# A change to a kernel

A Trainium2 kernel in Tile. Each change is traced through the code before it is run; then its result is given, and at the end why.

## The inputs

From the reference program:

~~~python
D_MODEL = 2048
BATCH = 1
SEQ = 256
DEPTH = 2
MLA_HEADS = 8
MLA_Q_LORA = 512
MLA_KV_LORA = 512
MLA_NOPE = 128
MLA_ROPE = 64
MLA_V = 128
MLA_QK = MLA_NOPE + MLA_ROPE
MLSTM_HEADS = 4
MLSTM_DK = 128
MLSTM_DV = 256
MLSTM_CHUNK = 128
CONV_WIDTH = 4
FORGET_BIAS = 3.0
DIL_HEADS = 16
DIL_HEAD_DIM = 128
DIL_PATTERNS = ((128, 1), (512, 4), (2048, 16))
DIL_BLOCK = 128
Q_BLOCK = 128
D_FF = 4 * D_MODEL
ROPE_THETA = 10000.0
NORM_EPS = 1e-6
N_EVEN = (DEPTH + 1) // 2
N_ODD = DEPTH // 2
EVEN_SPLIT_SIZES = (MLA_Q_LORA, MLA_KV_LORA, MLA_ROPE, 2 * MLSTM_HEADS * MLSTM_DK,
                    MLSTM_HEADS * MLSTM_DV, MLSTM_HEADS, MLSTM_HEADS, MLSTM_HEADS * MLSTM_DV)
EVEN_IN = sum(EVEN_SPLIT_SIZES)
EVEN_MIX = MLA_HEADS * MLA_V + MLSTM_HEADS * MLSTM_DV
ODD_MIX = DIL_HEADS * DIL_HEAD_DIM
kernel_name = 'hybrid_mla_mlstm_dilated_trunk'
_drawn_inputs = setup_inputs
def setup_inputs(seed: int = 0) -> dict:
    key = jax.random.key(seed)
    ks = jax.random.split(key, 18)
    f32 = jnp.float32
    res = (2 * DEPTH) ** -0.5
    def dense(k, shape, fan_in, gain=1.0):
        return jax.random.normal(k, shape, f32) * (gain * fan_in ** -0.5)
    def norm_gain(k, shape):
        return 1.0 + 0.05 * jax.random.normal(k, shape, f32)
    return {
        'x': jax.random.normal(ks[0], (BATCH, SEQ, D_MODEL), f32),
        'norm_mix': norm_gain(ks[1], (DEPTH, D_MODEL)),
        'norm_mlp': norm_gain(ks[2], (DEPTH, D_MODEL)),
        'ev_w_in': dense(ks[3], (N_EVEN, D_MODEL, EVEN_IN), D_MODEL),
        'mla_q_norm': norm_gain(ks[4], (N_EVEN, MLA_Q_LORA)),
        'mla_w_uq': dense(ks[5], (N_EVEN, MLA_Q_LORA, MLA_HEADS * MLA_QK), MLA_Q_LORA),
        'mla_kv_norm': norm_gain(ks[6], (N_EVEN, MLA_KV_LORA)),
        'mla_w_ukv': dense(ks[7], (N_EVEN, MLA_KV_LORA, MLA_HEADS * (MLA_NOPE + MLA_V)), MLA_KV_LORA),
        'mlstm_conv_w': dense(ks[8], (N_EVEN, CONV_WIDTH, 2 * MLSTM_HEADS * MLSTM_DK), CONV_WIDTH),
        'mlstm_conv_b': 0.01 * jax.random.normal(ks[9], (N_EVEN, 2 * MLSTM_HEADS * MLSTM_DK), f32),
        'mlstm_b_i': 0.1 * jax.random.normal(ks[10], (N_EVEN, MLSTM_HEADS), f32),
        'mlstm_b_f': FORGET_BIAS + 0.1 * jax.random.normal(ks[11], (N_EVEN, MLSTM_HEADS), f32),
        'ev_w_out': dense(ks[12], (N_EVEN, EVEN_MIX, D_MODEL), EVEN_MIX, res),
        'od_w_qkv': dense(ks[13], (N_ODD, D_MODEL, 3 * ODD_MIX), D_MODEL),
        'od_w_out': dense(ks[14], (N_ODD, ODD_MIX, D_MODEL), ODD_MIX, res),
        'mlp_w1': dense(ks[15], (DEPTH, D_MODEL, D_FF), D_MODEL),
        'mlp_w2': dense(ks[16], (DEPTH, D_FF, D_MODEL), D_FF, res),
        'norm_final': norm_gain(ks[17], (D_MODEL,)),
    }
def setup_inputs(seed=0):
    import zlib
    import numpy as np
    out = dict(_drawn_inputs(seed))
    spreads = {}
    factors = {'norm_mix': 4.209,
     'mla_q_norm': 8.0,
     'mla_kv_norm': 8.0,
     'mlstm_conv_b': 200.0,
     'mlstm_b_i': 24.712,
     'mlstm_b_f': 64.0}
    for name, (base, spread) in spreads.items():
        noise = np.random.default_rng([zlib.crc32(name.encode()), seed]).standard_normal(out[name].shape)
        drawn = base * np.exp(spread * noise) if base else spread * noise
        out[name] = __import__('jax').numpy.asarray(drawn.astype(out[name].dtype))
    for name, factor in factors.items():
        out[name] = (out[name] * factor).astype(out[name].dtype)
    return out
~~~

## The kernel

This version passes the check below. Parts that the changes do not touch are left out, as marked.

~~~python
from contextlib import ExitStack
import numpy as np
import concourse.bass as bass
import concourse.tile as tile
from concourse import mybir
from concourse._compat import with_exitstack
F32 = mybir.dt.float32
FR = mybir.dt.float32r
AF = mybir.ActivationFunctionType
OP = mybir.AluOpType
P = 128
S = 256
NB = 2
D = 2048
KD = D // P
FF = 8192
NQ = 4
SEVEN = 6
EPS = 1e-6
BIG = -3.0e38
MLA_SCALE = 192 ** -0.5
DIL_SCALE = 128 ** -0.5
ML_SCALE = 128 ** -0.5
THETA = 10000.0
def _shape_constants():
    f = np.float32
    r = np.arange(P)
    ident = np.eye(P, dtype=f)
    cum = (r[:, None] <= r[None, :]).astype(f)
    tri = np.where(r[None, :] <= r[:, None], 0.0, BIG).astype(f)
    zero = np.zeros((P, P), f)
    causal = np.concatenate([tri, zero, tri], 1)
    causal_t = np.concatenate([tri.T, zero, tri.T], 1)
    def log_count(d):
        c = ((d >= 0) & (d <= 128)).astype(int) + ((d >= 0) & (d % 4 == 0)) + ((d >= 0) & (d % 16 == 0))
        return np.where(c > 0, np.log(np.maximum(c, 1)) / DIL_SCALE, BIG).astype(f)
    d0 = r[:, None] - r[None, :]
    dil = np.concatenate([log_count(d0), log_count(d0 + P), log_count(d0)], 1)
    def angles(dim):
        half = dim // 2
        inv = f(THETA) ** (-np.arange(half, dtype=f) * f(2.0) / f(dim))
        ang = np.arange(S, dtype=f)[:, None] * inv[None, :].astype(f)
        return np.cos(ang), np.sin(ang)
    def by_token(t):
        return t.reshape(NB, P, -1).transpose(1, 0, 2).reshape(P, -1)
    cos, sin = angles(64)
    c64, s64 = by_token(np.concatenate([cos, cos], 1)), by_token(np.concatenate([-sin, sin], 1))
    qc, qs = np.concatenate([cos.T] * 4, 0), np.concatenate([sin.T, sin.T, -sin.T, -sin.T], 0)
    cos, sin = angles(128)
    oc, os_ = np.concatenate([cos.T, cos.T], 0), np.concatenate([sin.T, -sin.T], 0)
    first = np.concatenate([ident, cum], 1)
    even = np.concatenate([causal, causal_t, c64, s64, qc, qs], 1)
    odd = np.concatenate([dil, oc, os_], 1)
    return tuple(np.ascontiguousarray(t, dtype=f) for t in (first, even, odd))
@with_exitstack
def trunk(ctx: ExitStack, tc: tile.TileContext, plan, a, c_first, c_even, c_odd, out):
    nc = tc.nc
    const = ctx.enter_context(tc.tile_pool(name="const", bufs=1))
    xpool = ctx.enter_context(tc.tile_pool(name="xpool", bufs=1))
    tpool = ctx.enter_context(tc.tile_pool(name="tpool", bufs=1))
    wpool = ctx.enter_context(tc.tile_pool(name="wpool", bufs=1))
    pacc = ctx.enter_context(tc.tile_pool(name="pacc", bufs=1, space=bass.MemoryType.PSUM))
    pmis = ctx.enter_context(tc.tile_pool(name="pmis", bufs=4, space=bass.MemoryType.PSUM))
    n_t = [0]
    def t_tile():
        n_t[0] += 1
        return tpool.tile([P, 2, S], FR, name=f"T{n_t[0]}", tag="T", bufs=16)
    mpool = [None]
    def m_tile():
        n_t[0] += 1
        return mpool[0].tile([P, 2, S], FR, name=f"M{n_t[0]}", tag="M", bufs=17)
    n_a = [0]
    def acc(name, bank=None):
        if bank is None:
            bank = n_a[0] % 4
            n_a[0] += 1
        return pacc.tile([P, 512], F32, name=name, tag=f"acc{bank}", bufs=1)
    def mis(name):
        return pmis.tile([P, 512], F32, name=name, tag="mis")
    n_w = [0]
    def weights(w, k0, kt, c0, n):
        name, layer, row = w
        stream, tiles = plan[name, layer]
        ranges = c0 if isinstance(c0, tuple) else ((c0, n),)
        raw = load(w, [(k0 + k, c, m) for k in range(kt) for c, m in ranges], (kt, n))
        return halves(raw)
    def load(w, blocks, shape, pool=wpool, tag="raw", bufs=4):
        name, layer, row = w
        stream, tiles = plan[name, layer]
        at = sum(m for t in tiles for _, _, m in t) * P
        tiles.append([(row + k * P, c, m) for k, c, m in blocks])
        kt, n = shape
        n_w[0] += 1
        raw = pool.tile([P, kt, n], F32, name=f"wr{n_w[0]}", tag=tag, bufs=bufs)
        nc.sync.dma_start(raw, stream[at:at + P * kt * n].rearrange("(p k n) -> p k n", k=kt, n=n))
        return raw
    def halves(raw, pool=None, tag="", bufs=4):
        n_w[0] += 1
        hi = (pool or wpool).tile(list(raw.shape), FR, name=f"wh{n_w[0]}", tag=f"hi{tag}", bufs=bufs)
        lo = (pool or wpool).tile(list(raw.shape), FR, name=f"wl{n_w[0]}", tag=f"lo{tag}", bufs=bufs)
        nc.scalar.activation(hi, raw, AF.Copy)
        nc.vector.tensor_tensor(lo, raw, hi.bitcast(F32), OP.subtract)
        return hi, lo
    def mm_tokens(accs, n, T, hi, lo, first, last):
        for b in range(NB):
            mm_three(accs[b][:, :n], operand(T, b), (hi, lo), first, last)
    def operand(T, b):
        if isinstance(T, tuple):
            pt, j = T
            i = (1 + b) if j == 0 else 3 * b
            return pt[:, 0, i, :], pt[:, 1, i, :]
        return T[:, 0, b * P:(b + 1) * P], T[:, 1, b * P:(b + 1) * P]
    def mm_three(ac, stat, mov, first, last):
        (xh, xl), (hi, lo) = stat, mov
        nc.tensor.matmul(ac, xh, hi, start=first, stop=False)
        nc.tensor.matmul(ac, xh, lo, start=False, stop=False)
        nc.tensor.matmul(ac, xl, hi, start=False, stop=last)
    def mm_feats(acs, Ts, hi, lo, first, last):
        n, F = len(Ts), len(acs)
        for j in range(n):
            for f in range(F):
                nc.tensor.matmul(acs[f], hi[:, j, f * P:(f + 1) * P], Ts[j].rearrange("p a t -> p (a t)"),
                                 start=first and j == 0, stop=False)
        for f in range(F):
            for j in range(n):
                nc.tensor.matmul(acs[f][:, :S], lo[:, j, f * P:(f + 1) * P], Ts[j][:, 0, :],
                                 start=False, stop=last and j == n - 1)
    def steps_tokens(Ts, w, c0, n, evac, kt=2, order=None, name="a", split_first=False):
        order = list(order if order is not None else range(len(Ts)))
        box = {}
        groups = [order[i:i + kt] for i in range(0, len(order), kt)]
        if split_first:
            groups[:1] = [[k] for k in groups[0]]
        def make(gi, g):
            def go():
                if gi == 0:
                    box["a"] = [acc(f"{name}{b}") for b in range(NB)]
                hi, lo = weights(w, g[0], len(g), c0, n)
                for j, k in enumerate(g):
                    mm_tokens(box["a"], n, Ts[k], hi[:, j, :], lo[:, j, :],
                              gi == 0 and j == 0, gi == len(groups) - 1 and j == len(g) - 1)
                if gi == len(groups) - 1:
                    evac(box["a"])
            return go
        return [make(gi, g) for gi, g in enumerate(groups)]
    def steps_seven(pool, H, pairs, w, c, early, late, name="y", hold=()):
        box = {}
        rest = [k for k in range(len(H) // 2) if k not in pairs and k not in hold]
        def seven(k):
            first, last = k == pairs[0], k == pairs[-1]
            end = last and not rest
            t = {}
            def product(ac, i, h, l, j, last):
                pt = H[2 * k][0]
                mm_three(ac, (pt[:, 0, i, :], pt[:, 1, i, :]), (h[:, j, :], l[:, j, :]), first, last)
            def go_a():
                if first:
                    box["m"] = {i: mis(f"{name}m{i}") for i in (1, 5, 7, 6)}
                m = box["m"]
                r0 = load(w, [(2 * k, c, 512), (2 * k + 1, c + 512, 512)], (2, 512))
                r1 = load(w, [(2 * k, c + 512, 512), (2 * k + 1, c, 512)], (2, 512), pool, "rb", 1)
                n_w[0] += 1
                ta = pool.tile([P, 2, 512], F32, name=f"ta{n_w[0]}", tag="ta", bufs=1)
                tb = pool.tile([P, 2, 512], F32, name=f"tb{n_w[0]}", tag="tb", bufs=1)
                nc.vector.tensor_tensor(ta, r0, r1[:, 0:1, :].to_broadcast([P, 2, 512]), OP.add)
                nc.vector.tensor_tensor(tb[:, 0, :], ta[:, 0, :], r0[:, 1, :], OP.add)
                nc.vector.tensor_tensor(tb[:, 1, :], tb[:, 0, :], r1[:, 1, :], OP.add)
                t[0] = h0, l0 = halves(r0)
                t[3] = halves(r1[:, 1:2, :])
                h1, l1 = halves(ta, pool, "t", 3)
                t[2] = halves(tb, pool, "t", 3)
                product(m[1], 1, h0, l0, 0, last)
                product(m[5], 5, h1, l1, 0, last)
                product(m[7], 4, h1, l1, 1, last)
            def go_b():
                if first:
                    box["c"] = {i: acc(f"{name}c{i[0]}{i[1]}", n) for n, i in enumerate(((1, 0), (0, 1), (0, 0)))}
                m, cc = box["m"], box["c"]
                product(m[6], 6, *t[2], 0, last)
                product(cc[1, 0], 3, *t[2], 1, end)
                product(cc[0, 1], 7, *t[0], 1, end)
                product(cc[0, 0], 0, *t[3], 0, end)
                if last:
                    early(m[1], m[5], m[6], m[7])
            return [go_a, go_b]
        def eight(k, j):
            def go():
                cc = box["c"]
                if k == rest[0] and j == 1:
                    cc[1, 1] = acc(f"{name}c11", 3)
                hi, lo = weights(w, 2 * k, 2, c + 512 * j, 512)
                for i in range(2):
                    for b in range(NB):
                        mm_three(cc[b, j], operand(H[2 * k + i], b), (hi[:, i, :], lo[:, i, :]),
                                 (b, j) == (1, 1) and k == rest[0] and i == 0,
                                 not hold and k == rest[-1] and i == 1)
                if k == rest[-1] and j == 1:
                    late(cc)
            return go
        return [seven(k) for k in pairs], [[eight(k, j) for j in range(2)] for k in rest]
    def steps_feats(Ts, w, c0, evac, n=256, name="f", kt=4, bank=None):
        box = {}
        groups = [range(i, i + kt) for i in range(0, len(Ts), kt)]
        def make(gi, g):
            def go():
                if gi == 0:
                    box["a"] = [acc(f"{name}{f}", bank) for f in range(n // P)]
                hi, lo = weights(w, g[0], kt, c0, n)
                mm_feats(box["a"], [Ts[k] for k in g], hi, lo, gi == 0, gi == len(groups) - 1)
                if gi == len(groups) - 1:
                    for f in range(n // P):
                        evac(f, box["a"][f])
            return go
        return [make(gi, g) for gi, g in enumerate(groups)]
    def both(pool, out, ac, name):
        t = pool.tile([P, S], F32, name=f"bt_{name}", tag="bt", bufs=2)
        nc.scalar.activation(t, ac[:, S:], AF.Copy)
        nc.vector.tensor_add(out, ac[:, :S], t)
    def rotate(pool, out, y, cos, sin, name):
        u = pool.tile([P, S], F32, name=f"ro_{name}", tag="ro", bufs=2)
        nc.vector.tensor_mul(out, y, cos)
        for i in range(2):
            src = slice(64 - 64 * i, 128 - 64 * i)
            nc.vector.tensor_mul(u[64 * i:64 * i + 64, :], y[src, :], sin[src, :])
        nc.vector.tensor_add(out, out, u)
    def split_to(T, src, scale=None):
        if scale is None:
            nc.scalar.activation(T[:, 0, :], src, AF.Copy)
            nc.vector.tensor_tensor(T[:, 1, :], src, T[:, 0, :].bitcast(F32), OP.subtract)
        else:
            nc.scalar.activation(T[:, 0, :], src, AF.Copy, scale=scale)
            nc.vector.scalar_tensor_tensor(T[:, 1, :], src, scale, T[:, 0, :].bitcast(F32),
                                           OP.mult, OP.subtract)
    x = [[xpool.tile([P, 512], F32, name=f"x{b}{c}") for c in range(4)] for b in range(NB)]
    cols = const.tile([P, 120], F32, name="cols")
    nc.scalar.dma_start(cols, a["vectors"])
    first = const.tile([P, 2 * P], F32, name="first")
    ident, cum = first[:, :P], first[:, P:]
    gates_b = cols[:, 112:120]
    def col(name, i):
        j = _COLUMN[name] + i
        return cols[:, j:j + 1]
    neg_half = const.tile([P, 8], F32, name="neg_half")
    nc.vector.memset(neg_half, -0.5)
    ones = const.tile([P, P], F32, name="ones")
    nc.vector.memset(ones, 1.0)
    junk = const.tile([P, 512], F32, name="junk")
    nc.scalar.activation(junk[:, 0:8], neg_half, AF.Square)
    class Norm:
        def __init__(self, gain, base, name):
            self.gain, self.base, self.name = gain, base, name
            self.ss = const.tile([P, NB, 4], F32, name=f"ss_{name}", tag="ss", bufs=2)
            self.var = const.tile([P, NB], F32, name=f"var_{name}", tag="var", bufs=2)
            self.T = [None] * KD
        def stats(self, c):
            for b in range(NB):
                nc.scalar.activation(junk, x[b][c], AF.Square, accum_out=self.ss[:, b, c:c + 1])
        def load(self, ks):
            n, g, j0 = len(ks), ks[0] // 2, ks[0] % 2
            raw = x[g % 2][g // 2].rearrange("p (j t) -> p j t", j=2)[:, j0:j0 + n, :]
            nc.sync.dma_start(raw, a["x_t"][g, :, j0:j0 + n, :])
            for j, k in enumerate(ks):
                self.T[k] = t_tile()
                split_to(self.T[k], raw[:, j, :], col(self.gain, self.base + k))
        def turn(self, c):
            for h in range(2):
                ps = mis(f"nt_{self.name}{c}{h}")
                for f in range(2):
                    for b in range(NB):
                        o = h * 256 + f * P
                        nc.tensor.transpose(ps[:, f * S + b * P:f * S + (b + 1) * P],
                                            x[b][c][:, o:o + P], ident)
                for f in range(2):
                    k = c * 4 + h * 2 + f
                    self.T[k] = t_tile()
                    split_to(self.T[k], ps[:, f * S:(f + 1) * S], col(self.gain, self.base + k))
        def close(self):
            s = const.tile([P, NB], F32, name=f"s_{self.name}", tag="s_sum", bufs=2)
            nc.vector.tensor_reduce(s, self.ss, mybir.AxisListType.X, OP.add)
            nc.vector.tensor_scalar(self.var, s, 1.0 / D, EPS, OP.mult, OP.add)
        def rstd(self):
            r = const.tile([P, NB], F32, name=f"rstd_{self.name}", tag="rstd", bufs=2)
            nc.gpsimd.tensor_tensor(r, self.var, neg_half[:, :NB], OP.pow)
            return r
        def inv_var(self):
            r = const.tile([P, NB], F32, name=f"iv_{self.name}", tag="rstd", bufs=2)
            nc.vector.reciprocal(r, self.var)
            return r
    def attn_scores(pool, ps, mask, scale, name):
        s = pool.tile([P, 384], F32, name=f"s_{name}", tag="s", bufs=2)
        m = pool.tile([P, 6], F32, name=f"m_{name}", tag="m", bufs=3)
        for b, (lo, hi) in enumerate(((0, P), (P, 384))):
            nc.vector.tensor_tensor_reduce(s[:, lo:hi], ps[:, lo:hi], mask[:, lo:hi], 1.0, -3.4e38,
                                           OP.add, OP.max, m[:, b:b + 1])
        nc.vector.tensor_scalar(m[:, 2:4], m[:, 0:2], -scale, None, OP.mult)
        return s, m
    def attn_probs(pool, s, m, scale, name):
        p = s
        r = pool.tile([P, 2], F32, name=f"r_{name}", tag="r", bufs=3)
        for b, (lo, hi) in enumerate(((0, P), (P, 384))):
            nc.scalar.activation(p[:, lo:hi], s[:, lo:hi], AF.Exp, bias=m[:, 2 + b:3 + b], scale=scale,
                                 accum_out=m[:, 4 + b:5 + b])
        nc.vector.reciprocal(r, m[:, 4:6])
        for b, (lo, hi) in enumerate(((0, P), (P, 384))):
            nc.vector.tensor_scalar(p[:, lo:hi], p[:, lo:hi], r[:, b:b + 1], None, OP.mult)
        return p
    def attn_turn(pool, p, name):
        ps = mis(f"pt_{name}")
        nc.tensor.transpose(ps[:, 0:P], p[:, 0:P], ident)
        nc.tensor.transpose(ps[:, P:2 * P], p[:, P:2 * P], ident)
        nc.tensor.transpose(ps[:, 2 * P:384], p[:, 2 * P:384], ident)
        pT = pool.tile([P, 384], F32, name=f"pT_{name}", tag="pT", bufs=2)
        nc.scalar.activation(pT, ps[:, :384], AF.Copy)
        return pT
    def attn_out(pT, v0, v1, name):
        ps = mis(f"po_{name}")
        nc.tensor.matmul(ps[:, 0:S], v0, pT[:, 0:S], start=True, stop=False)
        nc.tensor.matmul(ps[:, P:S], v1, pT[:, S:384], start=False, stop=True)
        T = m_tile()
        split_to(T, ps[:, 0:S])
        return T
    def token_row(pool, column, name):
        ps = mis(name)
        for b in range(NB):
            nc.tensor.transpose(ps[:, b * P:(b + 1) * P], column[:, b:b + 1].to_broadcast([P, P]), ident)
        r = pool.tile([P, S], F32, name=f"{name}_s")
        nc.vector.tensor_copy(r, ps[:, :S])
        return r
    def run(*streams):
        for st in streams:
            for go in st:
                go()
    def weave(main, side):
        done = 0
        for i, go in enumerate(main):
            go()
            want = (i + 1) * len(side) // max(1, len(main))
            while done < want:
                side[done]()
                done += 1
        for go in side[done:]:
            go()
    def woven(main, side):
        done = 0
        for i, go in enumerate(main):
            want = -(-(i + 1) * len(side) // len(main))
            run(side[done:want])
            done = want
            go()
    class Late:
        def __init__(self, mix):
            self.mix = mix
        def __len__(self):
            return len(self.mix)
        def __getitem__(self, k):
            return self.mix[k]
    def even_layer(norm):
        w_in, w_uq, w_ukv, w_out = ((n, 0, 0) for n in ("ev_w_in", "mla_w_uq", "mla_w_ukv", "ev_w_out"))
        st = ExitStack()
        mpool[0] = st.enter_context(tc.tile_pool(name="ev_mix", bufs=1))
        big = st.enter_context(tc.tile_pool(name="ev_big", bufs=1))
        sm = st.enter_context(tc.tile_pool(name="ev_small", bufs=1))
        even_c = sm.tile([P, 1536], F32, name="even_c")
# ... lines 364 to 367 left out
        X = Late(norm.T)
        R = {}
        cn = big.tile([P, NB, 1088], F32, name="cn", tag="big")
        css = sm.tile([P, 4], F32, name="css")
        def evac_c(c0, n):
            def go(ac):
                for b in range(NB):
                    nc.scalar.activation(cn[:, b, c0:c0 + n], ac[b][:, :n], AF.Copy, scale=R["rstd"][:, b:b + 1])
            return go
        cT = {}
        def latents():
# ... lines 379 to 382 left out
            cv = sm.tile([P, 4], F32, name="cv")
            nc.vector.tensor_scalar(cv, css, 1.0 / 512, EPS, OP.mult, OP.add)
            cr = sm.tile([P, 4], F32, name="cr")
# ... lines 386 to 390 left out
            t = sm.tile([P, NB, 64], F32, name="krt")
            u = sm.tile([P, NB, 64], F32, name="kru")
# ... lines 393 to 396 left out
            kr = sm.tile([P, NB, 2, P], F32, name="kr")
# ... lines 398 to 403 left out
        def latents_turn():
            for j, name in enumerate(("mla_q_norm", "mla_kv_norm")):
                cT[j] = []
                for h in range(2):
# ... lines 408 to 412 left out
                    for f in range(2):
                        T = m_tile()
# ... lines 415 to 420 left out
            krT = sm.tile([P, 2 * S], F32, name="krT_s")
            nc.vector.tensor_copy(krT, ps)
            R["krT"] = krT
        gt = sm.tile([P, NB, 8], F32, name="gt")
        og = big.tile([P, NB, 1024], F32, name="og")
        def evac_r(i, n):
            def go(ac):
                for b in range(NB):
                    r = R["rstd"][:, b:b + 1]
                    if i == 0:
                        nc.scalar.activation(gt[:, b, :], ac[b][:, 0:8], AF.Copy, scale=r)
                        nc.scalar.activation(og[:, b, 0:n - 8], ac[b][:, 8:n], AF.Copy, scale=r)
                    else:
                        o = i * 344 - 8
                        nc.scalar.activation(og[:, b, o:o + n], ac[b][:, :n], AF.Copy, scale=r)
            return go
        def out_gate():
            for b in range(NB):
                nc.scalar.activation(og[:, b, :], og[:, b, :], AF.Sigmoid)
        def gates():
            gb = sm.tile([P, NB, 8], F32, name="gb")
# ... lines 442 to 444 left out
            l = sm.tile([P, NB, 4], F32, name="lfa")
# ... lines 446 to 448 left out
            mn = sm.tile([P, NB, 4], F32, name="lfm")
            nc.vector.tensor_scalar(mn, f, 0.0, None, OP.min)
            lf = sm.tile([P, NB, 4], F32, name="lf")
# ... lines 452 to 457 left out
            bc = sm.tile([P, NB, 4], F32, name="bc")
            nc.vector.tensor_copy(bc[:, 0], ps[:, 0:4])
            nc.vector.tensor_copy(bc[:, 1], ps1[:, 0:4])
            am = sm.tile([P, NB, 4], F32, name="am")
            nc.vector.tensor_sub(am, gb[:, :, 0:4], bc)
            R["b"], R["a"] = bc, am
        def rows(src, h, name):
            ps = mis(name)
            for b in range(NB):
                nc.tensor.transpose(ps[:, b * P:(b + 1) * P], src[:, b, h:h + 1].to_broadcast([P, P]), ident)
            return ps
        mx = sm.tile([P, NB, 4], F32, name="mx")
        def maxima(h):
            def go():
                ps = rows(R["a"], h, f"ar{h}")
                j = sm.tile([P, 384], F32, name=f"arj{h}", tag="s", bufs=2)
                nc.vector.tensor_tensor_reduce(j[:, 0:P], ps[:, 0:P], causal[:, 0:P], 1.0, -3.4e38,
                                               OP.add, OP.max, mx[:, 0, h:h + 1])
                nc.vector.tensor_tensor_reduce(j[:, P:384], ps[:, 0:S], causal[:, P:384], 1.0, -3.4e38,
                                               OP.add, OP.max, mx[:, 1, h:h + 1])
            return go
        def maxima_end():
            nc.vector.tensor_scalar(mx, mx, 0.0, None, OP.max)
            t = sm.tile([P, NB, 4], F32, name="mrow")
            nc.vector.tensor_add(t, mx, R["b"])
            e = sm.tile([P, NB, 4], F32, name="emr")
            nc.scalar.activation(e, t, AF.Exp, scale=-1.0)
            R["emr"] = e
        E = {}
        def decay(h):
            def go():
                ps = rows(mx, h, f"mr{h}")
                e = big.tile([P, 384], F32, name=f"E{h}", tag="E", bufs=4)
                nc.vector.tensor_sub(e[:, 0:S], causal_t[:, 0:S], ps[:, 0:S])
                nc.vector.tensor_sub(e[:, S:384], causal_t[:, S:384], ps[:, P:S])
                nc.scalar.activation(e[:, 0:S], e[:, 0:S], AF.Exp, bias=R["a"][:, 0, h:h + 1])
                nc.scalar.activation(e[:, S:384], e[:, S:384], AF.Exp, bias=R["a"][:, 1, h:h + 1])
                E[h] = e
            return go
        QK = {}
        pads = []
        def evac_qk(c):
            def go(f, ac):
                i = c * 2 + f
                t = sm.tile([P, S], F32, name=f"qt{i}", tag="w", bufs=6)
                both(sm, t, ac, f"c{i}")
                m = sm.tile([P, S + 3], F32, name=f"qm{i}", tag="w", bufs=6)
                nc.vector.memset(m[:, 0:3], 0.0)
                nc.vector.tensor_mul(m[:, 3:], t, R["rrow"])
                y = sm.tile([P, S], F32, name=f"qy{i}", tag="w", bufs=6)
# ... lines 508 to 512 left out
                g = sm.tile([P, S], F32, name=f"qg{i}", tag="w", bufs=6)
                nc.scalar.activation(g, y, AF.Sigmoid)
                q = big.tile([P, S], F32, name=f"QK{i}", tag="QK", bufs=8)
# ... lines 516 to 518 left out
        def ml_scores(h):
            def go():
                ps = mis(f"ms{h}")
                q, k = QK[h], QK[4 + h]
                nc.tensor.matmul(ps[:, 0:S], k[:, 0:P], q, start=True, stop=True)
                nc.tensor.matmul(ps[:, S:384], k[:, P:S], q[:, P:S], start=True, stop=True)
                nc.vector.scalar_tensor_tensor(E[h], ps[:, 0:384], ML_SCALE, E[h], OP.mult, OP.mult)
            return go
        def v_ones():
            R["va"] = va = big.tile([P, NB, 4, 258], F32, name="va", tag="big")
            for b in range(NB):
                nc.vector.memset(va[:, b, :, 256:258], 1.0)
        def evac_v(c):
            def go(ac):
                va = R["va"]
                for b in range(NB):
                    nc.scalar.activation(va[:, b, 2 * c:2 * c + 2, 0:256],
                                         ac[b].rearrange("p (h d) -> p h d", h=2), AF.Copy,
                                         scale=R["rstd"][:, b:b + 1])
            return go
        mix = [None] * 16
        HM = {}
        def ml_out(h):
            def go():
                va = R["va"]
                for b in range(NB):
# ... lines 545 to 551 left out
                    dn = sm.tile([P, 2], F32, name=f"dn{h}{b}", tag="dn", bufs=3)
# ... lines 553 to 556 left out
                    hm = sm.tile([P, S], F32, name=f"hm{h}{b}", tag="w", bufs=6)
# ... lines 558 to 561 left out
        def ml_turn(h):
            def go():
                ps = mis(f"mt{h}")
                for f in range(2):
                    for b in range(NB):
                        nc.tensor.transpose(ps[:, f * S + b * P:f * S + (b + 1) * P],
                                            HM[h, b][:, f * P:(f + 1) * P], ident)
                for f in range(2):
                    T = m_tile()
                    split_to(T, ps[:, f * S:(f + 1) * S])
                    mix[8 + 2 * h + f] = T
            return go
        QT, KT, QR, V = {}, {}, {}, {}
        def pair(p):
            def evac_qn(f, ac):
                if f == 0:
                    QT[p] = sm.tile([P, 512], F32, name=f"QT{p}", tag="QT", bufs=2)
                both(sm, QT[p][:, f * S:(f + 1) * S], ac, f"qn{p}{f}")
            def evac_k(f, ac):
                if f == 0:
                    KT[p] = sm.tile([P, 512], F32, name=f"KT{p}", tag="KT", bufs=2)
                both(sm, KT[p][:, f * S:(f + 1) * S], ac, f"k{p}{f}")
            def evac_qr(f, ac):
                y = sm.tile([P, S], F32, name=f"qr{p}", tag="w", bufs=6)
                both(sm, y, ac, f"qr{p}")
                QR[p] = sm.tile([P, S], F32, name=f"QR{p}", tag="QR", bufs=2)
                rotate(sm, QR[p], y, rope_c, rope_s, f"qr{p}")
            def evac_v(ac):
                V[p] = sm.tile([P, NB, 256], F32, name=f"V{p}", tag="V", bufs=2)
                for b in range(NB):
                    nc.scalar.activation(V[p][:, b, :], ac[b][:, :256], AF.Copy)
# ... lines 593 to 601 left out
        AT = {}
        def at_a(h):
            def go():
                p, i = h // 2, h % 2
                ps = mis(f"as{h}")
                q, k = QT[p][:, i * S:(i + 1) * S], KT[p][:, i * S:(i + 1) * S]
                qr, kr = QR[p], R["krT"][:, i * S:(i + 1) * S]
                for lo, qs, n in ((0, slice(0, P), P), (P, slice(P, S), S)):
                    nc.tensor.matmul(ps[:, lo:lo + n], q[:, qs], k[:, 0:n], start=True, stop=False)
                    nc.tensor.matmul(ps[:, lo:lo + n], qr[:, qs], kr[:, 0:n], start=False, stop=True)
                s, m = attn_scores(sm, ps, causal, MLA_SCALE, f"a{h}")
                AT[h] = attn_probs(sm, s, m, MLA_SCALE, f"a{h}")
            return go
        def at_b(h):
            def go():
                AT[h] = attn_turn(sm, AT[h], f"a{h}")
            return go
        def at_c(h):
            def go():
                p, i = h // 2, h % 2
                mix[h] = attn_out(AT[h], V[p][:, 0, i * P:(i + 1) * P], V[p][:, 1, i * P:(i + 1) * P], f"a{h}")
            return go
        def chunk_c(i):
            c0 = 364 * i
            n = min(364, 1088 - c0)
            return steps_tokens(X, w_in, c0, n, evac_c(c0, n), name="c")
        def chunk_r(i):
            return steps_tokens(X, w_in, 3136 + 344 * i, 344, evac_r(i, 344), name="r")
        def chunk_qk(c):
            return steps_feats(X, w_in, 1088 + 256 * c, evac_qk(c), name="qk")
        def chunk_v(c):
            return steps_tokens(X, w_in, 2112 + 512 * c, 512, evac_v(c), name="v")
        held = []
        start = steps_tokens(X, w_in, 0, 364, held.append, name="c", split_first=True)
        for i, go in enumerate(start):
            norm.load([i] if i < 2 else [2 * i - 2, 2 * i - 1])
            go()
        nxt = chunk_c(1)
        for g in range(KD // 2):
            if g < 4:
                for b in range(NB):
                    nc.sync.dma_start(x[b][g], a["x"][0, b * P:(b + 1) * P, g * 512:(g + 1) * 512])
                norm.stats(g)
            elif g == 5:
                nc.sync.dma_start(first, c_first)
                nc.sync.dma_start(even_c, c_even)
                norm.close()
                R["rstd"] = norm.rstd()
                evac_c(0, 364)(held[0])
            nxt[g]()
        run(chunk_c(2))
        weave(chunk_r(0), [latents, latents_turn, lambda: R.update(rrow=token_row(sm, R["rstd"], "rrow"))])
        weave(pair(0), [gates])
        weave(chunk_r(1), [maxima(h) for h in range(4)] + [maxima_end])
        weave(chunk_r(2), [at_a(0), decay(0), at_b(0), at_a(1), decay(1), at_c(0), at_b(1), decay(2), at_c(1), decay(3)])
        run(pair(1))
        weave(chunk_qk(0), [at_a(2), out_gate, at_b(2)])
        weave(chunk_qk(1), [at_a(3), at_c(2), at_b(3), at_c(3)])
        run(pair(2))
        weave(chunk_qk(2), [at_a(4), at_b(4)])
        weave(chunk_qk(3), [v_ones, at_a(5), at_c(4), at_b(5), at_c(5)])
        run(pair(3))
        weave(chunk_v(0), [ml_scores(0), at_a(6), ml_scores(1), at_b(6), ml_scores(2), at_c(6)])
        weave(chunk_v(1), [at_a(7), ml_out(0), ml_turn(0), at_b(7), ml_out(1), ml_scores(3), at_c(7), ml_turn(1)])
        def evac_out(c):
            def go(ac):
                for b in range(NB):
                    nc.vector.tensor_add(x[b][c], ac[b], x[b][c])
            return go
        return mix, w_out, evac_out, [ml_out(2), ml_out(3), ml_turn(2), ml_turn(3)], st
    def odd_layer(norm):
        w_qkv, w_out = ("od_w_qkv", 0, 0), ("od_w_out", 0, 0)
        st = ExitStack()
        mpool[0] = st.enter_context(tc.tile_pool(name="od_mix", bufs=1))
        sm = st.enter_context(tc.tile_pool(name="od_small", bufs=1))
        odd_c = sm.tile([P, 896], F32, name="odd_c")
        nc.gpsimd.dma_start(odd_c, c_odd)
        dil = odd_c[:, 0:384]
        X = Late(norm.T)
        norm.close()
        rstd = norm.rstd()
        N = {}
        rope = []
        def tables():
            row = token_row(sm, rstd, "orow")
            for i in range(2):
                t = sm.tile([P, S], F32, name=f"orope{i}")
                nc.vector.tensor_mul(t, odd_c[:, 384 + i * S:384 + (i + 1) * S], row)
                rope.append(t)
        def evac_qk(g, w, j):
            def go(f, ac):
                if f == 0:
                    N["T" + w, g, j] = sm.tile([P, 512], F32, name=f"T{w}{g}{j}", tag="T" + w, bufs=3)
                y = sm.tile([P, S], F32, name=f"y{w}{g}{j}{f}", tag="y", bufs=2)
                both(sm, y, ac, f"{w}{g}{j}{f}")
                rotate(sm, N["T" + w, g, j][:, f * S:(f + 1) * S], y, rope[0], rope[1], f"{w}{g}{j}{f}")
            return go
        def evac_v(g):
            def go(ac):
                v = sm.tile([P, NB, 512], F32, name=f"v{g}", tag="v", bufs=2)
                for b in range(NB):
                    nc.scalar.activation(v[:, b, :], ac[b], AF.Copy, scale=rstd[:, b:b + 1])
                N["v", g] = v
            return go
        mix = [None] * 16
        AT = {}
        def at_a(h):
            def go():
                g, i = h // 4, h % 4
                sl = (i % 2) * S
                q, k = N["Tq", g, i // 2][:, sl:sl + S], N["Tk", g, i // 2][:, sl:sl + S]
                ps = mis(f"os{h}")
                nc.tensor.matmul(ps[:, 0:P], q[:, 0:P], k[:, 0:P], start=True, stop=True)
                nc.tensor.matmul(ps[:, P:384], q[:, P:S], k, start=True, stop=True)
                s, m = attn_scores(sm, ps, dil, DIL_SCALE, f"o{h}")
                AT[h] = attn_probs(sm, s, m, DIL_SCALE, f"o{h}")
            return go
        def at_b(h):
            def go():
                AT[h] = attn_turn(sm, AT[h], f"o{h}")
            return go
        def at_c(h):
            def go():
                g, i = h // 4, h % 4
                v = N["v", g]
                mix[h] = attn_out(AT[h], v[:, 0, i * P:(i + 1) * P], v[:, 1, i * P:(i + 1) * P], f"o{h}")
            return go
        def side(g):
            h = 4 * g
            return [at_a(h), at_a(h + 1), at_b(h), at_a(h + 2), at_b(h + 1), at_c(h), at_a(h + 3), at_b(h + 2),
                    at_c(h + 1), at_b(h + 3), at_c(h + 2), at_c(h + 3)]
        def group(g):
            return (sum([steps_feats(X, w_qkv, 2048 * i + 512 * g + 256 * j, evac_qk(g, w, j), name=w)
                         for i, w in enumerate("qk") for j in range(2)], [])
                    + steps_tokens(X, w_qkv, 4096 + 512 * g, 512, evac_v(g), name="v"))
        g0 = group(0)
        run(g0[:2], [lambda: norm.turn(2), lambda: norm.turn(3)], g0[2:3], [tables], g0[3:])
        for g in range(1, 4):
            weave(group(g), side(g - 1))
        def evac_out(c):
            def go(ac):
                for b in range(NB):
                    nc.vector.tensor_add(x[b][c], ac[b], x[b][c])
            return go
        return mix, w_out, evac_out, side(3), st
    def two_chunks(T, w, c, evac, ks):
        box = {}
        groups = [ks[i:i + 2] for i in range(0, len(ks), 2)]
        def make(gi, g, j):
            def go():
                if gi == 0:
                    box[j] = [acc(f"o{b}") for b in range(NB)]
                hi, lo = weights(w, g[0], 2, (c + j) * 512, 512)
                for i, k in enumerate(g):
                    mm_tokens(box[j], 512, T[k], hi[:, i, :], lo[:, i, :],
                              gi == 0 and i == 0, gi == len(groups) - 1 and i == 1)
                if gi == len(groups) - 1:
                    evac(c + j)(box[j])
            return go
        return [make(gi, g, j) for gi, g in enumerate(groups) for j in range(2)]
    def project(mix, w_out, evac, side, norm):
        T = Late(mix)
        main = two_chunks(T, w_out, 0, evac, list(range(16)))
        n = 12
        weave(main[:n], side)
        run(main[n:])
        norm.stats(0)
        norm.stats(1)
        c2 = steps_tokens(T, w_out, 1024, 512, evac(2), name="o")
        weave(c2, [lambda: norm.turn(0), lambda: norm.turn(1)])
        norm.stats(2)
        c3 = steps_tokens(T, w_out, 1536, 512, evac(3), name="o")
        weave(c3, [lambda: norm.turn(2)])
        norm.stats(3)
    def finish(H, wq, early, scale, sm):
        gfs = []
        for i, (o, n, tag, bufs) in enumerate(((0, 1024, "hp", 1), (1024, 512, "bt", 2), (1536, 512, "bt", 2))):
            g = sm.tile([P, n], F32, name=f"gf{i}", tag=tag, bufs=bufs)
            nc.gpsimd.dma_start(g, a["norm_final"][o:o + n].rearrange("(o d) -> o d", o=1).to_broadcast([P, n]))
            gfs.append((o, n, g))
        def gf(lo, hi):
            return next(g[:, lo - o:hi - o] for o, n, g in gfs if o <= lo < o + n)
        NF = len(H)
        ss = [sm.tile([P, 5], F32, name=f"ss_f{b}") for b in range(NB)]
        def stats(b, i, v):
            nc.scalar.activation(junk[:, :v.shape[-1]], v, AF.Square, accum_out=ss[b][:, i:i + 1])
        def gain(c):
            def go():
                for b in range(NB):
                    nc.vector.tensor_mul(x[b][c], x[b][c], gf(c * 512, (c + 1) * 512))
            return go
        def add(b, c, lo, hi, ac):
            v = x[b][c][:, lo:hi]
            nc.vector.scalar_tensor_tensor(v, ac[:, lo:hi], scale["s"][:, b:b + 1], v, OP.mult, OP.add)
        for c in range(2):
            for b in range(NB):
                stats(b, c, x[b][c])
        hold = [NF // 2 - 2, NF // 2 - 1]
        box = {}
        seven, eight = steps_seven(sm, H, [0, 1, 2], wq, 1024, early, box.update, hold=hold)
        weave(sum([a + b for a, b in zip(seven, eight)], []), [gain(0), gain(1)])
        w = {(k, j): weights(wq, 2 * k, 2, 1024 + 512 * j, 512) for j in range(2) for k in hold}
        for b in range(NB):
            pieces = [(0, 0, 512), (1, 0, 512)] if b == 0 else [(0, 0, 512), (1, 0, 256), (1, 256, 512)]
            t = sm.tile([P, 3], F32, name=f"var_f{b}")
            for i, (j, lo, hi) in enumerate(pieces):
                ac, v = box[b, j] if lo == 0 else mis("z"), x[b][2 + j][:, lo:hi]
                for k in hold:
                    h, l = w[k, j]
                    for e in range(2):
                        mm_three(ac[:, lo:hi], operand(H[2 * k + e], b), (h[:, e, lo:hi], l[:, e, lo:hi]),
                                 lo > 0 and k == hold[0] and e == 0, k == hold[-1] and e == 1)
                add(b, 2 + j, lo, hi, ac)
                if hi < 512:
                    add(b, 2 + j, hi, 512, ac)
                stats(b, 2 + i, v)
                if i == len(pieces) - 2:
                    nc.vector.tensor_reduce(t[:, 0:1], ss[b][:, :3 + i], mybir.AxisListType.X, OP.add)
                    nc.vector.tensor_scalar(t[:, 1:2], t[:, 0:1], 1.0 / D, EPS, OP.mult, OP.add)
                if i < len(pieces) - 1:
                    nc.vector.tensor_mul(v, v, gf(1024 + 512 * j + lo, 1024 + 512 * j + hi))
            nc.vector.scalar_tensor_tensor(t[:, 0:1], ss[b][:, 1 + len(pieces):2 + len(pieces)], 1.0 / D, t[:, 1:2],
                                           OP.mult, OP.add)
            nc.gpsimd.tensor_tensor(t[:, 2:3], t[:, 0:1], neg_half[:, :1], OP.pow)
            r = t[:, 2:3]
            rows = slice(b * P, (b + 1) * P)
            _, lo, hi = pieces[-1]
            nc.vector.tensor_scalar(x[b][0], x[b][0], r, None, OP.mult)
            nc.sync.dma_start(out[0, rows, 0:512], x[b][0])
            nc.scalar.activation(x[b][2], x[b][2], AF.Copy, scale=r)
            nc.scalar.dma_start(out[0, rows, 1024:1536], x[b][2])
            nc.vector.scalar_tensor_tensor(x[b][3][:, lo:hi], x[b][3][:, lo:hi], r, gf(1536 + lo, 1536 + hi),
                                           OP.mult, OP.mult)
            if lo > 0:
                nc.vector.tensor_scalar(x[b][3][:, :lo], x[b][3][:, :lo], r, None, OP.mult)
            nc.sync.dma_start(out[0, rows, 1536:2048], x[b][3])
            nc.scalar.activation(x[b][1], x[b][1], AF.Copy, scale=r)
            nc.scalar.dma_start(out[0, rows, 512:1024], x[b][1])
    def mlp(layer, norm, nxt):
        st = ExitStack()
        sm = st.enter_context(tc.tile_pool(name=f"mlp{layer}", bufs=1))
        X = Late(norm.T)
        scale = {}
        NF = FF // NQ // P
        def evac_h(H):
            def make(c):
                box = {}
                def go(f, ac):
                    t = sm.tile([P, 512], F32, name="bt_h", tag="bt", bufs=2)
                    nc.scalar.activation(t, ac, AF.Copy)
                    u = sm.tile([P, S], F32, name="hu", tag="hu", bufs=2)
                    nc.vector.tensor_add(u, t[:, :S], t[:, S:])
                    nc.scalar.activation(u, u, AF.Relu)
                    if c >= SEVEN:
                        nc.scalar.activation(u, u, AF.Square)
                        H[2 * c + f] = sm.tile([P, 2, S], FR, name="ht", tag="ht", bufs=2 * (NF // 2 - SEVEN))
                        split_to(H[2 * c + f], u)
                        return
                    if f == 0:
                        box["r"] = sm.tile([P, 8, P], F32, name="hp", tag="hp", bufs=1)
                    r = box["r"]
                    dst = r[:, 1:3, :] if f == 0 else r[:, 0:4:3, :]
                    v = u.rearrange("p (b t) -> p b t", b=NB)
                    nc.scalar.activation(dst, v, AF.Square)
                    if f == 1:
                        nc.vector.tensor_tensor(r[:, 4:6, :], r[:, 1:3, :], r[:, 2:4, :], OP.subtract)
                        nc.vector.tensor_tensor(r[:, 6, :], r[:, 5, :], r[:, 1, :], OP.subtract)
                        nc.vector.tensor_tensor(r[:, 7, :], r[:, 0, :], r[:, 6, :], OP.add)
                        pt = sm.tile([P, 2, 8, P], FR, name="pt", tag="pt", bufs=SEVEN)
                        nc.scalar.activation(pt[:, 0], r, AF.Copy)
                        nc.vector.tensor_tensor(pt[:, 1], r, pt[:, 0].bitcast(F32), OP.subtract)
                        H[2 * c], H[2 * c + 1] = (pt, 0), (pt, 1)
                return go
            return make
        def early_y(c):
            def go(m1, m5, m6, m7):
                def add(b, j, src):
                    v = x[b][c + j]
                    nc.vector.scalar_tensor_tensor(v, src, scale["s"][:, b:b + 1], v, OP.mult, OP.add)
                p = sm.tile([P, 512], F32, name="yp", tag="yp", bufs=1)
                q = sm.tile([P, 512], F32, name="yq", tag="yq", bufs=1)
                nc.scalar.activation(p, m1, AF.Copy)
                add(0, 0, m1)
                nc.vector.tensor_add(p, m6, p)
                nc.vector.tensor_add(q, m7, p)
                nc.vector.tensor_sub(p, m5, p)
                add(1, 0, q)
                nc.vector.tensor_sub(q, m5, q)
                add(0, 1, p)
                add(1, 1, q)
            return go
        def late_y(c):
            def go(cc):
                for b, j in ((1, 1), (1, 0), (0, 1), (0, 0)):
                    v = x[b][c + j]
                    nc.vector.scalar_tensor_tensor(v, cc[b, j], scale["s"][:, b:b + 1], v, OP.mult, OP.add)
            return go
        def blocks(q, H):
            ev = evac_h(H)
            def block(i):
                def go():
                    run(steps_feats(X, ("mlp_w1", layer, 0), q * (FF // NQ) + i * P,
                                    lambda f, ac: ev[i // 2](i % 2, ac), n=P, name="h", kt=8, bank=3))
                return go
            ev = [ev(c) for c in range(NF // 2)]
            return [block(i) for i in range(NF)], ev
        H = [None] * NF
        hs, ev = blocks(0, H)
        steps = steps_feats(X, ("mlp_w1", layer, 0), 0, ev[0], name="h")
        run(steps[:3])
        norm.turn(3)
        run(steps[3:])
        norm.close()
        scale["s"] = norm.inv_var()
        for c in range(1, NF // 4):
            run(steps_feats(X, ("mlp_w1", layer, 0), c * 256, ev[c], name="h"))
        for q in range(NQ):
            last = q == NQ - 1
            wq = ("mlp_w2", layer, q * (FF // NQ))
            seven, eight = steps_seven(sm, H, list(range(SEVEN)), wq, 0, early_y(0), late_y(0))
            woven(hs[NF // 2:], sum(seven, []))
            run(*eight)
            if last and nxt is None:
                finish(H, wq, early_y(2), scale, sm)
                break
            pairs = list(range(3 if last else SEVEN))
            seven, eight = steps_seven(sm, H, pairs, wq, 1024, early_y(2), late_y(2))
            if last:
                nxt.stats(0)
                nxt.stats(1)
                steps = sum([a + b for a, b in zip(seven, eight)] + eight[len(seven):], [])
                run(steps[:-1], [lambda: nxt.turn(0)], steps[-1:], [lambda: nxt.turn(1)])
                break
            H = [None] * NF
            hs, _ = blocks(q + 1, H)
            sv = sum(seven, [])
            woven(hs[:NF // 2], sv)
            run(*eight)
        if nxt is not None:
            nxt.stats(2)
            nxt.stats(3)
        return st
    n0 = Norm("norm_mix", 0, "mix0")
    n1 = Norm("norm_mlp", 0, "mlp0")
    mix, w_out, ev, side, st = even_layer(n0)
    project(mix, w_out, ev, side, n1)
    st.close()
    n2 = Norm("norm_mix", 16, "mix1")
    mlp(0, n1, n2).close()
    n3 = Norm("norm_mlp", 16, "mlp1")
    mix, w_out, ev, side, st = odd_layer(n2)
    project(mix, w_out, ev, side, n3)
    st.close()
    mlp(1, n3, None).close()
_WEIGHTS = ("ev_w_in", "mla_w_uq", "mla_w_ukv", "ev_w_out", "od_w_qkv", "od_w_out", "mlp_w1", "mlp_w2")
_VECTORS = ("norm_mix", "norm_mlp", "mla_q_norm", "mla_kv_norm", "mlstm_conv_w", "mlstm_conv_b")
_COLUMN = {"norm_mix": 0, "norm_mlp": 32, "mla_q_norm": 64, "mla_kv_norm": 68, "mlstm_conv_w": 72,
           "mlstm_conv_b": 104}
def build(arrays):
    import concourse.bacc as bacc
    nc = bacc.Bacc("TRN2", target_bir_lowering=False, num_devices=1)
    a = {n: np.asarray(v) for n, v in arrays.items()}
    feeds, args, plan = {}, {}, {}
    def give(name, v):
        v = np.ascontiguousarray(v)
        feeds["in_" + name] = v
        args[name] = nc.dram_tensor("in_" + name, v.shape, F32, kind="ExternalInput").ap()
    give("x", a["x"])
    give("x_t", a["x"][0].reshape(S, KD // 2, 2, P).transpose(1, 3, 2, 0))
    give("vectors", np.concatenate(
        [a[n].reshape(-1, P).T for n in _VECTORS]
        + [np.broadcast_to(a[n].reshape(1, 4), (P, 4)) for n in ("mlstm_b_i", "mlstm_b_f")], 1))
    give("norm_final", a["norm_final"])
    for name in _WEIGHTS:
        for layer in range(a[name].shape[0]):
            flat = nc.dram_tensor(f"in_{name}{layer}", (a[name][layer].size,), F32, kind="ExternalInput").ap()
            plan[name, layer] = (flat, [])
    consts = []
    for i, v in enumerate(_shape_constants()):
        feeds[f"const_{i}"] = v
        consts.append(nc.dram_tensor(f"const_{i}", v.shape, F32, kind="ExternalInput").ap())
    out = nc.dram_tensor("out_0", (1, S, D), F32, kind="ExternalOutput").ap()
    with tile.TileContext(nc) as tc:
        trunk(tc, plan, args, *consts, out)
    for (name, layer), (_, tiles) in plan.items():
        w = a[name][layer]
        feeds[f"in_{name}{layer}"] = np.concatenate(
            [np.concatenate([w[r:r + P, c:c + m] for r, c, m in blocks], 1).reshape(-1) for blocks in tiles])
    return nc, feeds
def kernel(**inputs):
    from concourse.bass_utils import run_bass_kernel_spmd
    nc, feeds = build(inputs)
    r = run_bass_kernel_spmd(nc, [feeds], core_ids=[0])
    return r.results[0]["out_0"]
~~~

## The check

Each version is built for the chip and then run in the instruction-level simulator with its race detector on. The run must end, and the outputs must be finite and agree with the reference within bounds. A version can fail by a data race, a semaphore race, a deadlock, NaN or inf, wrong values, a read of memory that it has not written, or a refusal by the build. The simulator fills memory that was never written with NaN and refuses most reads of bytes that still belong to an earlier tile. Tile gives a tile its slot at its first write; tiles of one tag take their slots in the order in which the code first writes them, while other ready work may be reordered; a deadlock over slots is found when the kernel is built. The race detector takes semaphore waits and drains, with what follows from them, as order. Queue order serves between TensorE's matmuls and transposes, except in the row-tile case below; on another engine it does not order a compute instruction's write after an earlier compute instruction's read, whatever the distance. It also counts as data races, when nothing orders them, two engines on one PSUM bank and 32-partition quadrant, reads included; two matmuls from different row tiles of one tiling mode into one bank and quadrant; and two Pool instructions in which different Q7 cores both read or both write the same 16 partitions, the cores being counted from each operand's start partition. A wait on an engine's compute instruction covers its earlier compute instructions. Most reads of SBUF or PSUM bytes last written under another tensor's name are refused, padding included.

## Change 1, to the kernel above

~~~diff
--- before.py
+++ after.py
@@ -15,7 +15,7 @@
 KD = D // P
 FF = 8192
 NQ = 4
-SEVEN = 6
+SEVEN = 7
 EPS = 1e-6
 BIG = -3.0e38
 MLA_SCALE = 192 ** -0.5
@@ -878,8 +878,8 @@
                 def add(b, j, src):
                     v = x[b][c + j]
                     nc.vector.scalar_tensor_tensor(v, src, scale["s"][:, b:b + 1], v, OP.mult, OP.add)
-                p = sm.tile([P, 512], F32, name="yp", tag="yp", bufs=1)
-                q = sm.tile([P, 512], F32, name="yq", tag="yq", bufs=1)
+                p = sm.tile([P, 512], F32, name="yp", tag="bt", bufs=2)
+                q = sm.tile([P, 512], F32, name="yq", tag="bt", bufs=2)
                 nc.scalar.activation(p, m1, AF.Copy)
                 add(0, 0, m1)
                 nc.vector.tensor_add(p, m6, p)
@@ -918,7 +918,7 @@
         for q in range(NQ):
             last = q == NQ - 1
             wq = ("mlp_w2", layer, q * (FF // NQ))
-            seven, eight = steps_seven(sm, H, list(range(SEVEN)), wq, 0, early_y(0), late_y(0))
+            seven, eight = steps_seven(sm, H, list(range(SEVEN - 1)), wq, 0, early_y(0), late_y(0))
             woven(hs[NF // 2:], sum(seven, []))
             run(*eight)
             if last and nxt is None:
~~~

### Trace

1. The diff, hunk by hunk.
 - `SEVEN = 6` becomes 7. It sets the branch `if c >= SEVEN` in `evac_h`, `bufs=SEVEN` of tag "pt", `bufs=2 * (NF // 2 - SEVEN)` of tag "ht", and the pair lists in `mlp`.
 - `early_y`: `p` and `q` move from tags "yp" and "yq" (one slot each) to tag "bt" with two slots, shared with `t` in `evac_h` and the gain tiles of `finish`.
 - First `steps_seven` call of each quarter: `range(SEVEN - 1)`, so still pairs 0 to 5.

2. Space. NF = 8192/4/128 = 16, so there are 8 pairs. "pt" is 2·8·128·4 = 8192 bytes a slot, 6 slots to 7: +8192. "ht" is 2048 bytes a slot, 4 slots to 2: −4096. "yp" and "yq" vanish: −4096. "bt" already has two slots of 2048. The net change is 0 bytes, so the build meets no new space limit.

3. Does pair 6, now a tuple, reach a reader that expects an "ht" tile? In the first call `rest` = [6, 7], and `eight` reads through `operand(H[2 * k + i], b)`. For j=0 it takes blocks 1 and 2; for j=1 it takes blocks 0 and 3. `dst` writes `r[:, 1:3, :]` for f=0 and `r[:, 0:4:3, :]` for f=1. The blocks match, and `finish` with hold [6, 7] uses `operand` too.

4. Accumulation flags with `rest` = [7] in the second call. `rest[0]` and `rest[-1]` are both 7. At j=1 `cc[1, 1]` takes bank 3, starts at i=0 and stops at i=1. The other three groups start in `seven(0)` on banks 0 to 2 and stop at i=1. `late(cc)` runs after j=1. Every group has one start and one stop.

5. Can "pt" rotation stall? The second call weaves 14 side steps with 8 blocks; done before block i is 2, 4, 6, 7, 9, 11, 13, 14. New pair 0 is written at block 1, needing old pair 0, whose readers are side steps 0 and 1: issued. Middle, new pair 2 at block 5: old pair 2 ended at step 5, and 11 are issued. Last, new pair 3 at block 7: old pair 3 ended at step 7, and 14 are issued. New pairs 4, 5 and 6 come in the next quarter, after all old readers.

6. The first call has 12 side steps: counts 2, 3, 5, 6, 8, 9, 11, 12. `seven(4)` begins before block index 5, and pair 4 was finished at index 1. `seven(5)` begins at index 6, with pair 5 finished at index 3. "ht" has two slots for H[14] and H[15], whose old readers are in `run(*eight)` of the previous quarter. This closes.

7. "bt" inside the ordinary quarters. `t` of `evac_h` is dead after `tensor_add(u, ...)`. `p` then `q` are first written in that order and their last readers, `add(0, 1, p)` and `add(1, 1, q)`, need no further "bt" tile. A later `t` waits only for them. No cycle appears here.

8. "bt" inside `finish`, reached by `mlp(1, n3, None)`. Its first loop makes gains with `(1024, 512, "bt", 2), (1536, 512, "bt", 2)` and fills them by `nc.gpsimd.dma_start`. Both slots are now held: gf1 for columns 1024–1535, gf2 for 1536–2047. Their readers are `tensor_mul(v, v, gf(1024 + 512 * j + lo, ...))` and the final `scalar_tensor_tensor(... gf(1536 + lo, 1536 + hi) ...)`, in the `for b` loop.

9. Between these, `steps_seven(sm, H, [0, 1, 2], wq, 1024, early, ...)` runs with `early` = `early_y(2)`. At the last pair it first writes `p` by `nc.scalar.activation(p, m1, AF.Copy)`. That is the third "bt" tile after gf1 and gf2, so it needs gf1's slot or gf2's. Could gf1 be released without `p`? Its last reader is b=1, j=0, on `x[1][2]`. That multiply follows `add(1, 0, q)` of `early_y(2)`, which updates `x[1][2]`, and `q` comes from `tensor_add(q, m7, p)`. So `p` waits for gf1's readers, and the last of them waits for `p`.

10. Could another order avoid it? gf1 and gf2 are written before `p` in code order, and tiles of one tag keep that order. gf2's final read also comes after updates of `x[1][3]` that include `add(1, 1, q)`. Neither slot can come free. The old "yp" and "yq" slots stood outside this circle.

11. Weighing: space, pair layout, flags and "pt"/"ht" rotation all close. The slot cycle in `finish` holds on every schedule and is met while the kernel is built, before any value is computed. The forecast is a deadlock over tag "bt".

Verdict before the run: it deadlocks (chance of passing: 3 in 100).

### Result

The version deadlocked.

~~~text
DeadlockException: Deadlock detected!
Tile yp_19944 (needed by I-19946, InstActivation from kernel.py::883) is waiting for a slot of tag 'bt' of pool 'mlp1' (bufs=2); all of that tag's slots are held by gf1_19714, gf2_19716.
Tile z_20093 (needed by I-20094, InstMatmult from kernel.py::115) is waiting for a slot of tag 'mis' of pool 'pmis' (bufs=4); all of that tag's slots are held by ym1_19724, ym5_19725, ym6_19727, ym7_19726.
If the tiles on a line above must be live at the same time, raise bufs= for their tag or give some of them another tag.
  line 993, in kernel: nc, feeds = build(inputs)
  line 984, in build: with tile.TileContext(nc) as tc:
~~~

## Trying a fix

Steps 8 to 10 found it: yp_19944 at line 883 is that third "bt" tile, and gf1_19714 and gf2_19716 hold both slots. z_20093 waits behind the four ym tiles that `early` must release. Loading gf1 and gf2 after the weave lets `p` and `q` go first.

~~~diff
--- before.py
+++ after.py
@@ -776,8 +776,9 @@
     def finish(H, wq, early, scale, sm):
         gfs = []
-        for i, (o, n, tag, bufs) in enumerate(((0, 1024, "hp", 1), (1024, 512, "bt", 2), (1536, 512, "bt", 2))):
+        def fetch(i, o, n, tag, bufs):
             g = sm.tile([P, n], F32, name=f"gf{i}", tag=tag, bufs=bufs)
             nc.gpsimd.dma_start(g, a["norm_final"][o:o + n].rearrange("(o d) -> o d", o=1).to_broadcast([P, n]))
             gfs.append((o, n, g))
+        fetch(0, 0, 1024, "hp", 1)
         def gf(lo, hi):
             return next(g[:, lo - o:hi - o] for o, n, g in gfs if o <= lo < o + n)
@@ -800,5 +801,7 @@
         box = {}
         seven, eight = steps_seven(sm, H, [0, 1, 2], wq, 1024, early, box.update, hold=hold)
-        weave(sum([a + b for a, b in zip(seven, eight)], []), [gain(0), gain(1)])
+        weave(sum([s + e for s, e in zip(seven, eight)], []), [gain(0), gain(1)])
+        fetch(1, 1024, 512, "bt", 2)
+        fetch(2, 1536, 512, "bt", 2)
         w = {(k, j): weights(wq, 2 * k, 2, 1024 + 512 * j, 512) for j in range(2) for k in hold}
         for b in range(NB):
~~~

`p` and `q` now precede gf1 and gf2 in tag "bt", and their readers need neither gain tile. `early` can finish and free the four "mis" slots. gain(0) and gain(1) read only gf0, while the `for b` loop begins after both loads. The comprehension names become `s` and `e`, so `a` inside `fetch` stays the argument of `trunk`. No tile is added, so space is unchanged. What remains is a value fault of the seventh pair that the deadlock hid. Chance of passing: 90 in 100.

The patched version passed the check.

The run confirms that the check passes with `SEVEN = 7` and both "bt" moves intact; it was not run on a chip. The patch cures the fault for the check by changing which tiles come first. It gives up loading gf1 and gf2 ahead of the woven products, since they now wait for `p` and `q` to leave the slots. The value fault that the forecast left open did not show. The renaming to `s` and `e` was not needed: names bound in a list comprehension stay inside it, so `a` in `fetch` was the argument of `trunk` either way. The printed code shows no second place to mend.

## Why change 1 failed

The rule that decides is the check's own: a slot is given at a tile's first write, and the tiles of one tag are first written in code order. When every slot of a tag is held, at least one of the holders must therefore be able to finish without the tile that waits. In the kernel before the change, `p` and `q` had tags "yp" and "yq", one slot each, so gain tiles held through the whole weave blocked nothing.

On a chip. The build stops while the instructions are being ordered, so no program exists and nothing reaches a chip.

The trace in hindsight. The forecast was right. Step 9 decided it, with step 8 supplying the two holders and step 10 ruling out the other slot. Recounted, these hold: the space total of step 2, net 0, and the woven counts of steps 5 and 6. The second waiting line, on "mis", is not in the trace and follows from the first. The patched version keeps `SEVEN = 7` and passes, so the space, flag and rotation doubts of steps 2 to 6 are settled for this check. The deciding steps rest on no left-out lines.

To carry over. When a scratch tile is moved onto a tag shared with others, list every tile of that tag in code order at each call site of its helper, and check whether the earlier tiles that hold all of the tag's slots are each last read only after results that need the scratch tile.
